# A change to a kernel

A Trainium2 kernel in raw Bass for eight cores. Each change is traced through the code before it is run; then its result is given, and at the end why.

## The inputs

From the reference program:

~~~python
D_MODEL = 1024
BATCH = 1
SEQ = 1024
DEPTH = 1
DN_HEADS = 8
DN_HEAD_DIM = 128
DN_WIDTH = DN_HEADS * DN_HEAD_DIM
CONV_K = 4
CHUNK = 64
S5_WIDTH = D_MODEL // 2
S5_GROUP = 16
S5_GROUPS = S5_WIDTH // S5_GROUP
S5_STATE = 64
EPS = 1e-6
IN_COLS = 4 * DN_WIDTH + 2 * DN_HEADS + 2 * S5_WIDTH + 2 * D_MODEL
kernel_name = 'hybrid_deltanet_s5_adaln_block'
_drawn_inputs = setup_inputs
def setup_inputs(seed: int = 0) -> dict:
    key = jax.random.key(seed)
    ks = jax.random.split(key, 24)
    nrm = jax.random.normal
    L_, D_ = DEPTH, D_MODEL
    dt_dn = jnp.exp(jax.random.uniform(ks[4], (L_, DN_HEADS), minval=np.log(1e-3), maxval=np.log(1e-1)))
    lam_re = -0.5 + 0.01 * nrm(ks[8], (L_, S5_GROUPS, S5_STATE))
    lam_im = jnp.broadcast_to(np.pi * jnp.arange(S5_STATE, dtype=jnp.float32), (L_, S5_GROUPS, S5_STATE))
    return {
        'x': nrm(ks[0], (BATCH, SEQ, D_)),
        'c': nrm(ks[1], (BATCH, D_)),
        'w_ada': nrm(ks[2], (L_, D_, 3 * D_)) * (0.5 * D_ ** -0.5),
        'b_ada': 0.01 * nrm(ks[3], (L_, 3 * D_)),
        'w_in': nrm(ks[5], (L_, D_, IN_COLS)) * D_ ** -0.5,
        'dn_conv_w': nrm(ks[6], (L_, CONV_K, 3 * DN_WIDTH)) * CONV_K ** -0.5,
        'dn_a_log': jnp.log(jax.random.uniform(ks[7], (L_, DN_HEADS), minval=1.0, maxval=16.0)),
        'dn_dt_bias': dt_dn + jnp.log(-jnp.expm1(-dt_dn)),
        'dn_norm_w': 1.0 + 0.02 * nrm(ks[9], (L_, DN_HEAD_DIM)),
        'w_proj_a': nrm(ks[10], (L_, DN_WIDTH, D_)) * DN_WIDTH ** -0.5,
        's5_lambda_re': lam_re,
        's5_lambda_im': lam_im,
        's5_log_dt': jax.random.uniform(ks[11], (L_, S5_GROUPS), minval=np.log(1e-3), maxval=np.log(1e-1)),
        's5_b_re': nrm(ks[12], (L_, S5_GROUPS, S5_STATE, S5_GROUP)) * (2 * S5_GROUP) ** -0.5,
        's5_b_im': nrm(ks[13], (L_, S5_GROUPS, S5_STATE, S5_GROUP)) * (2 * S5_GROUP) ** -0.5,
        's5_c_re': nrm(ks[14], (L_, S5_GROUPS, S5_GROUP, S5_STATE)) * S5_STATE ** -0.5,
        's5_c_im': nrm(ks[15], (L_, S5_GROUPS, S5_GROUP, S5_STATE)) * S5_STATE ** -0.5,
        's5_d': nrm(ks[16], (L_, S5_WIDTH)),
        's5_glu_w': nrm(ks[17], (L_, S5_WIDTH, S5_WIDTH)) * S5_WIDTH ** -0.5,
        's5_glu_b': 0.01 * nrm(ks[18], (L_, S5_WIDTH)),
        'w_proj_b': nrm(ks[19], (L_, S5_WIDTH, D_)) * S5_WIDTH ** -0.5,
        'w_out': nrm(ks[20], (L_, D_, D_)) * D_ ** -0.5,
        'final_norm_w': 1.0 + 0.02 * nrm(ks[21], (D_,)),
    }
def setup_inputs(seed=0):
    import zlib
    import numpy as np
    out = dict(_drawn_inputs(seed))
    spreads = {}
    factors = {'b_ada': 8.0,
     'dn_norm_w': 22.071,
     's5_lambda_re': 64.0,
     's5_lambda_im': 43.816,
     's5_log_dt': 54.088,
     's5_b_re': 54.088,
     's5_b_im': 62.424,
     's5_c_re': 54.032,
     's5_c_im': 60.472,
     's5_glu_b': 64.0,
     'final_norm_w': 7.864,
     's5_glu_w': 3.725}
    for name, (base, spread) in spreads.items():
        noise = np.random.default_rng([zlib.crc32(name.encode()), seed]).standard_normal(out[name].shape)
        drawn = base * np.exp(spread * noise) if base else spread * noise
        out[name] = __import__('jax').numpy.asarray(drawn.astype(out[name].dtype))
    for name, factor in factors.items():
        out[name] = (out[name] * factor).astype(out[name].dtype)
    return out
~~~

## The kernel

This version passes the check below. Parts that the changes do not touch are left out, as marked.

~~~python
from contextlib import ExitStack
import concourse.bass as bass
from concourse import mybir
CORES = 8
P = 128
D = 1024
T = 1024
OWN = T // CORES
HEADS, HD = 8, 128
KT = D // P
NT = T // P
HALF = T // 2
# ... lines 13 to 16 left out
CG = P // GI
STEP = 8
NCH = T // STEP
# ... lines 20 to 22 left out
CW = 512
SUB = 16
LEVELS = (None, 16, 32, 64)
NL = len(LEVELS)
NM = NL - 1
NQ, GT = 2, NT // 2
# ... lines 29 to 35 stand in the diff
OWN_TILES = CW * KT // D
OWN_BLOCKS = ["z0", "z1", "ga0", "ga1", "gb0", "gb1"]
# ... lines 38 to 41 left out
def tile_of_turn(t):
    return TILE_DN + 3 * min(t, HEADS) + OWN_TILES * len([n for n in OWN_TURN if n < t])
# ... lines 44 to 50 left out
RW, RS = 3, 3
RL = 7
TILES_S5B = range(TILE_GLU + 1, TILE_DN)
TILE_LAST = tile_of_turn(TURNS - 1)
TILES_LAST = range(TILE_LAST + RW, TILE_LAST + RW + 11)
TILES_TAIL = range(TILE_OUT, NTILES)
LO_ON_DVE = set(range(TILE_GLU + 3, TILE_DN + 2, 2)) | {TILE_GLU} | set(range(TILE_LAST + 4, TILE_OUT, 2)) | set(range(TILE_OUT + 3, NTILES, 2))
F32, F32R = mybir.dt.float32, mybir.dt.float32r
# ... lines 59 to 65 stand in the diff
            return lambda name, shape, dt=F32: c.enter_context(nc.sbuf_tensor(name, shape, dt))
        def sem(name):
            return ctx.enter_context(nc.semaphore(name))
        sb = sb_in(ctx)
        cst = sb("cst", [P, NCONST, P])
# ... lines 71 to 73 left out
        cols = sb("cols", [P, HEADS, NCOL, NT])
        hH = sb("hH", [P, KT, T], F32R)
        hL = sb("hL", [P, KT, T], F32R)
        ps = ctx.enter_context(nc.psum_tensor("ps", [P, 8, 512], F32))
        ident = cst[:, IDENT, :]
# ... lines 79 to 84 stand in the diff
                    return raw_more[tiles][t - tiles[0]]
            return raw[:, t % RW, :]
# ... lines 87 to 96 left out
        def split_hi(act, t):
            act.wait_ge(w_landed[t % RL], 16 * (t // RL + 1))
            if t >= RS:
                act.wait_ge(w_used, t - RS + 1)
            act.activation(wH[:, t % RS, :], raw_of(t), ACT.Copy).then_inc(w_hi, 1)
        def split_lo(eng, t):
            eng.wait_ge(w_hi, t + 1)
            ins = eng.tensor_tensor(wL[:, t % RS, :], raw_of(t), wH[:, t % RS, :].bitcast(F32), ALU.subtract)
# ... lines 105 to 234 left out
        with ExitStack() as c1:
# ... lines 236 to 256 left out
            def h_lo(eng, k):
                eng.wait_ge(hH_done, k + 1)
                ins = eng.tensor_tensor(hL[:, k, :], xT[:, k, :], hH[:, k, :].bitcast(F32), ALU.subtract)
# ... lines 260 to 272 left out
            dgw, tmp, w1, ksb = (ada_place[:, n * CG * P:(n + 1) * CG * P].rearrange("p (g c) -> p g c", g=CG) for n in range(4))
# ... lines 274 to 286 left out
            W = HEADS * NT
# ... lines 288 to 293 left out
            flat = lambda t: t.rearrange("p g c -> p (g c)")
# ... lines 295 to 298 left out
            tab4 = [flat(tmp[:, :, :])[:, n * 512:n * 512 + GROUPS * STEP].rearrange("p (g c) -> p g c", g=GROUPS) for n in range(2)]
# ... lines 300 to 302 left out
            names = ("s5tab", "s5_rev", "un_done", "ug_full", "ug_done", "w_ready", "wT_full", "w1_done", "X_full",
                     "own_done", "pre_done", "J_full", "state", "p_done", "K_full", "ksb_done", "ksb_d", "dg_zero", "y_full",
                     "yo_done", "ba_in", "baH_done", "baL_done", "ba_full", "ba_copied", "J_copied", "ba_t", "ba_nat", "col_act", "col_dve", "col_pe")
            (s5tab, s5_rev, un_done, ug_full, ug_done, w_ready, wT_full, w1_done, X_full, own_done, pre_done, J_full, state,
             p_done, K_full, ksb_done, ksb_d, dg_zero, y_full, yo_done, ba_in, baH_done, baL_done, ba_full, ba_copied, J_copied, ba_t, ba_nat,
             col_act, col_dve, col_pe) = (sem(n) for n in names)
# ... lines 309 to 314 stand in the diff
            v4 = lambda t: t[:, :, :].rearrange("p g (k i) -> p g k i", i=GI)
            wt2 = s5c[:, :, :, :].rearrange("p a g i -> p (a g i)").rearrange("p (g c) -> p g c", g=CG)
            Bb = lambda c, i: s5b[:, c, g8(i), :].unsqueeze(2).to_broadcast([P, CG, STEP, GI])
            Av = lambda t, i: t[:, :, g8(i)].rearrange("p k g -> p g k").unsqueeze(3).to_broadcast([P, CG, STEP, GI])
# ... lines 319 to 322 left out
            def output_powers(eng, i, step, pt):
                C = lambda c, n: s5c[:, c, g8(i), :].unsqueeze(2).to_broadcast([P, CG, n, GI])
# ... lines 325 to 330 left out
            with nc.Block() as block:
                @block.sync
                def _(sp):
# ... lines 334 to 371 left out
                    for i in range(CT):
                        sp.wait_ge(yo_done, 2 * i + 2)
                        sp.dma_start(y_dram.rearrange("(c j) x -> c j x", j=STEP)[:, :, i * P:(i + 1) * P],
# ... lines 375 to 380 stand in the diff
                    act.dma_start(bada[:, :], a["bada"]).then_inc(small_in, 16)
                    def evict_x(n):
# ... lines 383 to 385 left out
                        act.activation(xT[:, :, n * P:(n + 1) * P], ps[:, 2 * (n % 2):2 * (n % 2) + 2, :].rearrange("p a (k t) -> p (a k) t", k=4),
                                       ACT.Copy).then_inc(xT_done, 1)
# ... lines 388 to 445 left out
                    act.activation(cols[:, :, C_BETA, :], ba[:, :, 0:HEADS].rearrange("p n h -> p h n"), ACT.Tanh, scale=0.5).then_inc(col_act, 1)
                    act.wait_ge(col_dve, 1)
                    act.activation(az, az, ACT.Exp, scale=-1.0).then_inc(col_act, 1)
                    act.wait_ge(col_act, 3)
                    act.activation(az, az, ACT.Ln, bias=1.0).then_inc(col_act, 1)
                    for i in range(CT):
# ... lines 452 to 454 left out
                        for n in range(2):
                            act.activation(yo[i % NY][:, :, 4 * n:4 * n + 4, :].rearrange("c j g i -> c g j i"),
                                           ps[0:OC, 4 + 2 * (i % 2) + n, :].rearrange("c (g j i) -> c g j i", g=4, j=STEP), ACT.Copy).then_inc(yo_done, 1)
                        if i == 1:
                            split_hi(act, TILE_LATE)
# ... lines 460 to 465 stand in the diff
                    pool.wait_ge(rstd_done, 1)
# ... lines 467 to 514 left out
                def _(pe):
# ... lines 516 to 628 left out
                    pe.matmul(ps[:, 3, :], cst[:, JSWAP, :], flat(t2), start=True, stop=True).then_inc(J_full, 1)
                    pe.wait_ge(state, 10)
                    for i in range(CT):
# ... lines 632 to 634 left out
                        if i == COL_AFTER:
                            pe.wait_ge(col_dve, 3)
# ... lines 637 to 643 stand in the diff
                        dve.wait_ge(sq_done, n + 1)
                        dve.tensor_scalar(ss[:, n:n + 1], ss[:, n:n + 1], 1.0 / D, EPS, ALU.mult, ALU.add).then_inc(ms_done, 1)
                        dve.wait_ge(rstd_done, n + 2)
                        dve.tensor_scalar(xr[:, n % RX, :], xr[:, n % RX, :], rstd[:, n:n + 1], None, ALU.mult).then_inc(xn_done, 1)
                    def column_block(f):
                        m, half = ADA[f]
                        dve.wait_ge(ada_used, 2 * f + 2)
                        dve.tensor_tensor(pick[:, :, :], ps[:, 4 + f % 2, :].rearrange("p (q d) -> p q d", q=4),
                                          cst[:, IDENT:IDENT + 1, :].to_broadcast([P, 4, P]), ALU.mult).then_inc(ada_out, 1)
# ... lines 653 to 761 left out
                    for i in range(CT):
# ... lines 763 to 766 left out
                        X = ps[:, 2:4, :].rearrange("p a (g c) -> p (a g) c", g=4)
# ... lines 768 to 798 left out
                    dve.tensor_tensor(z, ba[:, :, HEADS:2 * HEADS].rearrange("p n h -> p h n"),
                                      dtb.unsqueeze(2).to_broadcast([P, HEADS, NT]), ALU.add).then_inc(ba_nat, 1)
                    dve.wait_ge(ba_nat, 2)
                    dve.scalar_tensor_tensor(fl(az), fl(z), -1.0, fl(z), ALU.mult, ALU.max).then_inc(col_dve, 1)
                    dve.wait_ge(col_act, 4)
                    dve.scalar_tensor_tensor(fl(az), fl(z), 0.0, fl(az), ALU.max, ALU.add).then_inc(col_dve, 1)
# ... lines 805 to 816 stand in the diff
        gstack.close()
        tstack = ExitStack()
        yb = sb_in(tstack)("yb", [P, D])
# ... lines 820 to 971 left out
        with ExitStack() as c5:
            s5 = sb_in(c5)
# ... lines 974 to 980 left out
            dec7 = [s5(f"dec7{n}", [P, P]) for n in range(2)]
            kn = [s5(f"kn{n}", [P, NT, P]) for n in range(2)]
            Y = [s5(f"Y{n}", [P, NT, P]) for n in range(2)]
            vb, N_, X, mb, rg = (s5(n, [P, NT, P]) for n in ("vb", "Nm", "X", "mb", "rg"))
            R = s5("R", [P, NT, P // 2])
            pick16 = s5("pick16", [P, SUB - 1, P])
            eye16 = s5("eye16", [P, SUB])
            cw = s5("cw", [P, HEADS, 3 * CONV_K])
            csc = s5("csc", [P, 2, 6, NT])
            mh = s5("mh", [P, NT])
            ssk = s5("ssk", [P, 2, NT])
            st = s5("state_", [P, P])
            rb = s5("rb", [P, P])
# ... lines 994 to 999 stand in the diff
            X16, T16, N16 = (R[:, :, n * SUB:(n + 1) * SUB] for n in range(3))
# ... lines 1001 to 1008 stand in the diff
            conv_th = {s: sem("conv_th_" + s) for s in "qkv"}
            conv_ready = {s: sem("conv_ready_" + s) for s in "qkv"}
            acc_free = [sem("acc_free0"), sem("acc_free1")]
            a_full, a_free = [sem("a_full0"), sem("a_full1")], [sem("a_free0"), sem("a_free1")]
            r_full, r_done = [sem("r_full0"), sem("r_full1")], [sem("r_done0"), sem("r_done1")]
# ... lines 1014 to 1024 stand in the diff
                fills += [OWN_BLOCKS[n] for n in blocks_of_turn(t)]
# ... lines 1026 to 1030 left out
            quad = lambda tile, g: tile[:, GT * g:GT * g + GT, :]
            odd = lambda tile, n0, n1, b: tile[:, n0:n1, :].rearrange("p n (q two b) -> p n q two b", two=2, b=b)[:, :, :, 1, :]
            bank4 = lambda b: ps[:, b, :].rearrange("p (n d) -> p n d", n=GT)
            lev_r = lambda g: ps[:, LB + g, 0:GT * P // 2].rearrange("p (n d) -> p n d", n=GT)
            lev_y = lambda g: ps[:, LB + g, GT * P // 2:GT * P].rearrange("p (n d) -> p n d", n=GT)
            KS, AP, ST, QS = (ps[:, CB, n * P:(n + 1) * P] for n in range(4))
            KQ, O2, QQ = ps[:, SB, 0:P], ps[:, SB, P:2 * P], ps[:, SB, 2 * P:2 * P + 1]
            col = lambda h, c, n: cols[:, h, c, n:n + 1]
            chunk = lambda tile, n: tile[:, n * P:(n + 1) * P]
            UNITS_HEAD = 40
# ... lines 1041 to 1046 stand in the diff
                return slot + 1 if t < HEADS else -(-units_of(t) * (slot + 1) // SLOTS)
            def own_tiles_after(t, slot):
# ... lines 1049 to 1091 left out
            def units(pe, t, u0, u1):
                own0 = UNITS_HEAD if t < HEADS else 0
                for u in range(u0, min(u1, units_of(t))):
                    if u >= own0 + KT * len(blocks_of_turn(t)):
                        projection_unit(pe, u - own0 - KT * len(blocks_of_turn(t)))
                    elif u >= own0:
# ... lines 1098 to 1100 left out
            with nc.Block() as block:
                @block.sync
                def _(sp):
                    sp.dma_start(cw[:, :, :], a["conv"]).then_inc(S["cw_in"], 16)
# ... lines 1105 to 1113 stand in the diff
                            for g in range(NQ):
                                sp.wait_ge(y_lev[g], (NL - 1) * HEADS)
                        elif t == TILES_LAST[6]:
                            for g in range(NQ):
                                sp.wait_ge(a_full[g], a_no(HEADS - 1, ST_NV) + 1)
                        elif t == TILES_LAST[8]:
                            sp.wait_ge(S["o_done"], HEADS - 1)
                        load_w(sp, t)
                @block.tensor
                def _(pe):
                    def fill_a(h, stage, g):
                        if a_no(h, stage):
                            pe.wait_ge(a_free[g], a_no(h, stage))
                        return ps[:, AB + g, :]
                    def transposes(h, stage, g, src):
                        bank = fill_a(h, stage, g)
                        for n in range(GT):
                            tr = pe.transpose(bank[:, n * P:(n + 1) * P], src(GT * g + n), ident)
                        tr.then_inc(a_full[g], 1)
                    def keys(h):
# ... lines 1134 to 1148 stand in the diff
                            for n in range(GT):
                                c = chunk(kc[h % 3], GT * g + n)
                                mm = pe.matmul(bank[:, n * P:(n + 1) * P], c, c, start=True, stop=True)
                            mm.then_inc(a_full[g], 1)
                    def substitution(h, i):
                        pe.wait_ge(S["sub_done"], SUB_STEPS * h + 1 + 2 * i)
                        if i == 0 and not h:
                            pe.wait_ge(S["cw_in"], 64)
                        if i == 0 and h >= 2:
                            pe.wait_ge(S["o_done"], h - 1)
                        pe.matmul(ps[:, SB, 0:NT * (i + 1)], pick16[:, i, :], X16[:, :, 0:i + 1], start=True, stop=True).then_inc(S["sub_full"], 1)
                    def first_level(h):
                        for g in range(NQ):
                            pe.wait_ge(x_done[g], h + 1)
                            transposes(h, ST_M1, g, lambda n: X[:, n, :])
                    def level_r(h, l):
                        b = LEVELS[l]
                        for g in range(NQ):
                            if l < NM:
# ... lines 1168 to 1174 stand in the diff
                                c = GT * g + n
                                if l < NM:
                                    mm = pe.matmul(lev_r(g)[:, n, :], mb[:, c, :], odd(Y[h % 2], c, c + 1, b)[:, 0, :, :], start=True, stop=True)
                                else:
                                    mm = pe.matmul(lev_r(g)[0:b, n, :], N_[b:P, c, 0:b], Y[h % 2][b:P, c, b:P], start=True, stop=True)
                            mm.then_inc(r_full[g], 1)
                    def level_y(h, l):
                        for g in range(NQ):
                            pe.wait_ge(r_done[g], (NL - 1) * h + l)
                            if l >= 2:
                                pe.wait_ge(a_free[g], a_no(h, ST_X1) + l - 1)
# ... lines 1186 to 1197 left out
                    def chain(h, c):
# ... lines 1199 to 1209 left out
                        elif part == 1:
# ... lines 1211 to 1213 left out
                            if n:
                                pe.wait_ge(S["rb_done"], (NT - 1) * h + n)
                            elif h:
                                pe.wait_ge(S["o1_done"], h)
                            pe.matmul(AP, Y[h % 2][:, n, :], vb[:, n, :] if n == 0 else rb[:, :], start=True, stop=True).then_inc(S["ap_full"], 1)
                        else:
                            pe.wait_ge(S["xs_done"], NT * h + n + 1)
                            if n < LAST:
                                pe.matmul(ST, kn[h % 2][:, n, :], xs[:, :], start=True, stop=True).then_inc(S["st_full"], 1)
                            else:
                                pe.matmul(QS, qc[:, :], st[:, :], start=True, stop=True).then_inc(S["kq_full"], 1)
                    def own_attention(h):
                        pe.wait_ge(S["at_done"], h + 1)
                        pe.matmul(O2, attnT[:, :], xs[:, :], start=True, stop=True).then_inc(S["o2_full"], 1)
# ... lines 1228 to 1235 stand in the diff
                            gram(t)
                            units(pe, t, 38, units_of(t))
                            continue
                        for s in range(SLOTS):
                            if b < HEADS:
                                if s < SUB - 1:
                                    substitution(b, s)
                                elif s == SUB:
                                    first_level(b)
                                elif s >= SLOT_LEVEL:
                                    (level_r, level_y)[(s - SLOT_LEVEL) % 2](b, (s - SLOT_LEVEL) // 2 + 1)
                            units(pe, t, units_after(t, s - 1), units_after(t, s))
                            if c >= 0:
# ... lines 1249 to 1256 stand in the diff
                                pe.wait_ge(S["on_done"], g + 3)
                                for k in range(GT * g, min(GT * g + GT, HEADS - 1)):
                                    tr = pe.transpose(ps[:, AB + g, k % GT * P:(k % GT + 1) * P], Oall[:, k, :], ident)
                                tr.then_inc(S["turned"], 1)
                        u = units_after(t, SLOTS - 1)
                        if t < HEADS:
# ... lines 1263 to 1269 stand in the diff
                            own_attention(c)
                        if b < HEADS:
# ... lines 1272 to 1274 left out
                def _(act):
                    def evict(h, s, half):
# ... lines 1277 to 1279 left out
                        else:
                            act.wait_ge(w_used, tile_of_turn(h) + "kqv".index(s) + 1)
# ... lines 1282 to 1289 left out
                        bank = acc_bank(name)
# ... lines 1291 to 1298 left out
                    def tanh(h, s):
                        act.wait_ge(conv_step[s], 3 * h + 3)
                        if s == "q":
                            act.activation(cin["q"][:, 0:OWN], acc_q[:, :], ACT.Tanh, scale=0.5).then_inc(conv_th[s], 1)
                        else:
                            acc = kc[h % 3] if s == "k" else vc
                            act.activation(cin[s][:, CONV_K - 1:], acc[:, :], ACT.Tanh, scale=0.5).then_inc(conv_th[s], 1)
                    def keys(h):
                        for g in range(NQ):
                            act.wait_ge(a_full[g], a_no(h, ST_NK) + 1)
                            if g == 0 and h >= 2:
                                act.wait_ge(S["st_full"], (NT - 1) * (h - 1))
                                act.wait_ge(S["c_dve"], 3 * (h - 1))
                            act.activation(quad(kn[h % 2], g), bank4(AB + g), ACT.Copy)
                            if h:
                                act.wait_ge(r_full[g], (NL - 1) * h)
                            for n in range(GT):
# ... lines 1316 to 1332 stand in the diff
                        half = int(name[-1])
                        if name[0] == "z":
                            act.activation(zraw[:, half * CW:(half + 1) * CW], acc_bank(name), ACT.Copy)
                            dst = ztan[:, half * CW:(half + 1) * CW]
                        else:
                            c0 = ("ga", "gb").index(name[:2]) * D + half * CW
                            if c0 >= D:
                                act.wait_ge(S["o_done"], HEADS - 1)
                            dst = gtan[:, c0:c0 + CW]
                        act.activation(dst, acc_bank(name), ACT.Tanh, scale=0.5).then_inc(acc_free[fill_no[name] % 2], 1)
# ... lines 1343 to 1347 left out
                    def scaled(h, n):
                        act.wait_ge(S["ap_full"], NT * h + n + 1)
                        if n < LAST:
                            act.activation(xs[:, :], AP, ACT.Copy, scale=col(h, C_ES, n)).then_inc(S["xs_done"], 1)
                        else:
                            act.activation(xs[:, :], AP, ACT.Copy).then_inc(S["xs_done"], 1)
                    def level_r(h, l):
                        for g in range(NQ):
                            act.wait_ge(r_full[g], (NL - 1) * h + l)
                            r = P if l < NM else LEVELS[l]
                            act.activation(quad(R, g)[0:r], lev_r(g)[0:r], ACT.Copy).then_inc(r_done[g], 1)
                    def level_x(h, l):
                        for g in range(NQ):
                            act.wait_ge(a_full[g], a_no(h, ST_X1) + l)
                            act.activation(quad(X, g), bank4(AB + g), ACT.Copy).then_inc(a_free[g], 1)
                    act.wait_ge(S["cw_in"], 64)
                    for t in range(TURNS):
# ... lines 1365 to 1373 stand in the diff
                            evict(t, "q", 0)
                            split_hi(act, tile + 4)
# ... lines 1376 to 1379 left out
                            for n in blocks_of_turn(t):
                                for u in range(OWN_TILES):
                                    split_hi(act, tile_of_own(n) + u + 2)
                                own(n)
                            continue
                        for s in range(SLOTS):
                            l, second = (s - SLOT_LEVEL) // 2 + 1, (s - SLOT_LEVEL) % 2
                            if b < HEADS and s >= SLOT_LEVEL and not second:
                                level_r(b, l)
                            if c >= 0 and (s + 1) % 3 == 1:
# ... lines 1390 to 1399 stand in the diff
                                elif s == SUB - 1:
                                    evict(t, "k", 1)
                                    split_hi(act, tile + 2)
                            else:
                                own_split(t, own_tiles_after(t, s - 1) if s else 0, own_tiles_after(t, s))
                            if c >= 1 and s == 0:
                                act.wait_ge(S["o_done"], c)
                                act.activation(sqj[:, :], Oall[:, c - 1, :], ACT.Square, accum_out=sso[:, c - 1:c]).then_inc(S["so_done"], 1)
                            if t == TURNS - 1 and s in (7, 8):
# ... lines 1409 to 1411 left out
                                act.activation(oT[0][:, GT * g:GT * g + n, :], bank4(AB + g)[:, 0:n, :], ACT.Copy).then_inc(S["turned_hi"], 1)
# ... lines 1413 to 1425 left out
                        if c >= 0:
                            act.wait_ge(S["kq_full"], 2 * c + 2)
                            act.activation(o1s[:, :], QS, ACT.Copy, scale=col(c, C_EG, LAST)).then_inc(S["o1_done"], 1)
                        if t < HEADS:
                            own_decay(t)
                            split_hi(act, tile + 3)
# ... lines 1432 to 1434 left out
                            split_hi(act, tile + 4)
                        else:
                            assert t < TURNS - 1 or own_tiles_after(t, SLOTS - 1) == TILE_OUT - tile - 2
                            if t == HEADS:
                                own(blocks_of_turn(t)[-1])
# ... lines 1440 to 1452 stand in the diff
                                pool.wait_ge(a_free[g], a_no(h, ST_KK) + 1)
                                if h:
                                    pool.wait_ge(r_full[g], (NL - 1) * h)
                            elif l == 1:
                                pool.wait_ge(S["n16_done"], NQ * h + g + 1)
                            else:
                                pool.wait_ge(r_full[g], (NL - 1) * h + l - 1)
                            tt(quad(mb, g), quad(N_, g), cst[:, LEVEL0 + l:LEVEL0 + l + 1, :].to_broadcast([P, GT, P]), ALU.mult).then_inc(S["mb_done"], 1)
                    def scalings(h):
                        if h >= 2:
                            pool.wait_ge(S["rb_done"], (NT - 1) * (h - 1))
                        c = lambda n: csc[:, h % 2, n, :]
                        pool.wait_ge(S["c_dve"], 3 * h + 1)
                        tt(c(RK), c(SSE), mh[:, :], ALU.pow).then_inc(S["c_pool"], 1)
                        pool.wait_ge(S["c_dve"], 3 * h + 3)
                        tt(c(C2), c(C3), cols[:, h, C_EG, :], ALU.mult).then_inc(S["c_pool"], 1)
                        pool.wait_ge(S["c_pool"], 3 * h + 2)
                        tt(c(C1), cols[:, h, C_HB, :], c(RK), ALU.mult).then_inc(S["c_pool"], 1)
                    def own_decay(h):
                        pool.wait_ge(S["dt_act"], h + 1)
                        tt(dec7[h % 2][:, :], dec7[h % 2][:, :], cst[:, LE, :], ALU.mult).then_inc(S["dt_done"], 1)
                    def query_squares(h):
                        pool.wait_ge(conv_ready["q"], h + 1)
                        if h:
                            pool.wait_ge(S["o2_full"], h)
                        tt(qsq[:, :], qc[:, :], qc[:, :], ALU.mult).then_inc(S["qsq_done"], 1)
                    pool.memset(mh[:, :], -0.5).then_inc(S["const"], 1)
                    pool.wait_ge(S["const"], 1)
                    for t in range(TURNS):
# ... lines 1482 to 1488 stand in the diff
                            split_lo(pool, tile + 4)
                            scalings(t)
                            level(t, 0)
                            for n in blocks_of_turn(t):
                                for u in range(OWN_TILES):
# ... lines 1494 to 1500 stand in the diff
                            level(t, 0)
                            scalings(t)
                            own_decay(t)
# ... lines 1504 to 1527 left out
                def _(dve):
# ... lines 1529 to 1551 left out
                    def scalings(h):
                        dve.wait_ge(a_free[1], a_no(h, ST_NK) + 1)
                        if h >= 2:
                            dve.wait_ge(S["c_pool"], 3 * (h - 1))
                        c = lambda n: csc[:, h % 2, n, :]
                        dve.tensor_scalar(c(SSE), ssk[:, h % 2, :], 4 * EPS, None, ALU.add).then_inc(S["c_dve"], 1)
                        dve.wait_ge(S["c_dve"], 3 * h + 1)
                        dve.reciprocal(c(RK2), c(SSE)).then_inc(S["c_dve"], 1)
                        dve.wait_ge(S["c_dve"], 3 * h + 2)
                        tt(c(C3), cols[:, h, C_NB, :], c(RK2), ALU.mult).then_inc(S["c_dve"], 1)
# ... lines 1562 to 1570 stand in the diff
                        dve.wait_ge(S["mb_done"], NQ * NM * h + g + 1)
                        dve.tensor_reduce(quad(N16, g), quad(mb, g).rearrange("p n (q i) -> p n i q", i=SUB), AX, ALU.add).then_inc(S["n16_done"], 1)
                    def blocks_inverse(h):
                        dve.wait_ge(S["n16_done"], NQ * (h + 1))
                        dve.tensor_copy(X16[:, :, :], eye16[:, :].unsqueeze(1).to_broadcast([P, NT, SUB])).then_inc(S["sub_done"], 1)
                    def substitution(h, i):
# ... lines 1577 to 1580 left out
                        tt(T16[:, :, 0:i + 1], row, N16[:, :, i:i + 1].to_broadcast([P, NT, i + 1]), ALU.mult).then_inc(S["sub_done"], 1)
# ... lines 1582 to 1590 left out
                    def level_y(h, l):
                        for g in range(NQ):
                            dve.wait_ge(y_lev[g], (NL - 1) * h + l)
                            dve.wait_ge(a_free[g], a_no(h, ST_M1) + 1)
                            if l > 1:
                                dve.wait_ge(y_done[g], (NL - 1) * h + l - 1)
                            r = P if l < NM else LEVELS[l]
                            yv = quad(Y[h % 2], g).rearrange("p n (q two b) -> p (n q) two b", two=2, b=LEVELS[l])[0:r, :, 1, :]
                            tt(yv, yv, lev_y(g).rearrange("p n (q b) -> p (n q) b", b=LEVELS[l])[0:r], ALU.add).then_inc(y_done[g], 1)
                    def chain(h, c):
                        n, part = c // 3, c % 3
                        if part == 0:
                            dve.wait_ge(S["ks_full"], (NT - 1) * h + n)
                            dve.wait_ge(a_free[n // GT], a_no(h, ST_NV) + 1)
# ... lines 1605 to 1611 stand in the diff
                            dve.wait_ge(S["st_full"], (NT - 1) * h + n + 1)
                            if n == 0:
                                if h:
                                    dve.wait_ge(S["kq_full"], 2 * h)
                                dve.tensor_copy(st[:, :], ST).then_inc(S["s_done"], 1)
                            else:
                                dve.wait_ge(S["s_done"], (NT - 1) * h + n)
                                dve.scalar_tensor_tensor(st[:, :], st[:, :], col(h, C_EGL, n), ST, ALU.mult, ALU.add).then_inc(S["s_done"], 1)
                    def done_heads(s):
# ... lines 1621 to 1630 left out
                        elif s in (4, 5):
                            dve.wait_ge(S["ro_done"], 1)
                            dve.wait_ge(S["on_done"], 2)
                            for k in range(GT * (s - 4), min(GT * (s - 3), heads)):
                                ins = dve.scalar_tensor_tensor(Oall[:, k, :], Oall[:, k, :], ro[:, k:k + 1], zraw[:, k * HD:(k + 1) * HD],
# ... lines 1636 to 1722 left out
        with ExitStack() as c7:
# ... lines 1724 to 1741 left out
            bank4 = lambda b: ps[:, b, :].rearrange("p (n d) -> p n d", n=KT // 2)
            LH = HEADS - 1
            half = lambda n: slice(n * CW, (n + 1) * CW)
            quad = lambda t, n: t[:, n * KT // 2:(n + 1) * KT // 2, :]
            with nc.Block() as block:
# ... lines 1747 to 1754 left out
                def _(pe):
# ... lines 1756 to 1763 left out
                    for n in range(2):
                        pe.wait_ge(Z["mg_done"], 2 * n + 2)
                        for k in range(KT // 2):
                            col = n * CW + k * P
# ... lines 1768 to 1841 left out
def _layout(i):
# ... lines 1843 to 1863 left out
    col = lambda v: v.reshape(-1, P).T
# ... lines 1865 to 1867 left out
    cst = [p_ == f_, p_ <= f_, p_ > f_, p_ >= 0 * f_, 1.0 * (p_ == f_ + PS) - 1.0 * (p_ + PS == f_)]
# ... lines 1869 to 1896 left out
    for core in range(CORES):
# ... lines 1898 to 1904 left out
def kernel(**inputs):
# ... lines 1906 to 1908 left out
    nc = _bacc.Bacc("TRN2", target_bir_lowering=False, num_devices=1)
    maps = _layout(inputs)
# ... lines 1911 to 1916 stand in the diff
~~~

## The check

Each version is built for the chip and then run in the instruction-level simulator with its race detector on. The run must end, and the outputs must be finite and agree with the reference within bounds. A version can fail by a data race, a semaphore race, a deadlock, NaN or inf, wrong values, a read of memory that it has not written, or a refusal by the build. The simulator fills memory that was never written with NaN and refuses most reads of bytes that still belong to an earlier tile.

## Change 1, to the kernel above

~~~diff
--- before.py
+++ after.py
@@ -29,7 +29,7 @@
 SHIFT, SCALE, GATE = range(3)
 IDENT, LE, GT_, ONES, JSWAP, BLOCKS, LEVEL0 = range(7)
 NCONST = LEVEL0 + NL
-C_G, C_BETA, C_EG, C_ES, C_EGL, C_NB, C_HB = range(7)
+C_NG, C_BETA, C_EG, C_ES, C_EGL, C_NB, C_HB = range(7)
 NCOL = 7
 TILE_U, TILE_ZB, TILE_GLU, TILE_PB = 0, 4, 8, 10
 TILE_DN = 14
@@ -59,7 +59,7 @@
 ACT = mybir.ActivationFunctionType
 ALU = mybir.AluOpType
 AX = mybir.AxisListType.X
-def build_program(nc, a, out, y_dram):
+def build_program(nc, a, out, y_dram, g_dram):
     ctx = ExitStack()
     with ctx:
         def sb_in(c):
@@ -79,6 +79,7 @@
         w_landed = [sem(f"w_landed{n}") for n in range(RL)]
         w_hi, w_lo, w_lo_dve, w_used = sem("w_hi"), sem("w_lo"), sem("w_lo_dve"), sem("w_used")
         raw_more = {}
+        g_stored = sem("g_stored")
         def raw_of(t):
             for tiles in (TILES_S5B, TILES_LAST, TILES_TAIL):
                 if t in tiles:
@@ -309,6 +310,7 @@
             TILE_LATE = TILE_ZB + RW - 1
             taps_at = [ksb, raw_of(TILE_LATE).rearrange("p (g c) -> p g c", g=CG)]
             NK = len(taps_at)
+            g_rows = ksb[0:W, 0, :]
             dg_in = [sem(f"dg_in{n}") for n in range(NK)]
             y_stored = [sem(f"y_stored{n}") for n in range(NY)]
             g8 = lambda i: slice(i * CG, (i + 1) * CG)
@@ -375,6 +377,7 @@
                                      yo[i % NY].rearrange("c j g i -> c j (g i)")).then_inc(y_stored[i % NY], 16)
                     for n in range(NY):
                         sp.wait_ge(y_stored[n], 16 * CT // NY)
+                    sp.wait_ge(g_stored, 16)
                 @block.scalar
                 def _(act):
                     act.dma_start(cT[:, :], a["cT"]).then_inc(small_in, 16)
@@ -460,6 +463,9 @@
                         if i == COL_AFTER:
                             act.wait_ge(col_pe, 1)
                             act.activation(ex3.rearrange("p a b -> p (a b)"), ps[:, 3, 0:3 * HEADS * NT], ACT.Exp).then_inc(col_act, 1)
+                            act.activation(g_rows, ps[0:W, 3, 3 * W:3 * W + P], ACT.Copy).then_inc(col_act, 1)
+                            act.wait_ge(col_act, 6)
+                            act.dma_start(g_dram, g_rows).then_inc(g_stored, 16)
                 @block.gpsimd
                 def _(pool):
                     pool.memset(mhalf[:, :], -0.5).then_inc(rstd_done, 1)
@@ -637,7 +643,8 @@
                             gg = g.rearrange("p h n -> p (h n)")
                             pe.matmul(ps[:, 3, 0:W], cst[:, LE, :], gg, start=True, stop=True)
                             pe.matmul(ps[:, 3, W:2 * W], cst[:, GT_, :], gg, start=True, stop=True)
-                            pe.matmul(ps[:, 3, 2 * W:3 * W], cst[:, ONES, :], gg, start=True, stop=True).then_inc(col_pe, 1)
+                            pe.matmul(ps[:, 3, 2 * W:3 * W], cst[:, ONES, :], gg, start=True, stop=True)
+                            pe.matmul(ps[0:W, 3, 3 * W:3 * W + P], gg, cst[:, LE, :], start=True, stop=True).then_inc(col_pe, 1)
                 @block.vector
                 def _(dve):
                     def normalise(n):
@@ -805,12 +812,13 @@
                     dve.wait_ge(col_dve, 2)
                     dve.scalar_tensor_tensor(g, az, -1.0,
                                              ea.unsqueeze(2).to_broadcast([P, HEADS, NT]), ALU.mult, ALU.mult).then_inc(col_dve, 1)
-                    dve.wait_ge(col_dve, 3)
-                    dve.tensor_copy(cols[:, :, C_G, :], g).then_inc(col_dve, 1)
                     dve.tensor_scalar(cols[:, :, C_BETA, :], cols[:, :, C_BETA, :], 1.0, 0.5, ALU.add, ALU.mult).then_inc(col_dve, 1)
-                    dve.wait_ge(col_dve, 5)
+                    dve.wait_ge(col_dve, 4)
                     dve.tensor_scalar(cols[:, :, C_HB, :], cols[:, :, C_BETA, :], 0.5, None, ALU.mult).then_inc(col_dve, 1)
                     dve.tensor_scalar(cols[:, :, C_NB, :], cols[:, :, C_BETA, :], -1.0, None, ALU.mult).then_inc(col_dve, 1)
+                    dve.wait_ge(col_pe, 1)
+                    g_cols = ps[:, 3, 0:W].rearrange("p (h n) -> p h n", n=NT)
+                    dve.tensor_scalar(cols[:, :, C_NG, :], g_cols, -1.0, None, ALU.mult).then_inc(col_dve, 1)
                     dve.wait_ge(col_act, 5)
                     for n, c in enumerate((C_EG, C_ES, C_EGL)):
                         dve.tensor_copy(cols[:, :, c, :], ex3[:, n, :].rearrange("p (h n) -> p h n", n=NT)).then_inc(col_dve, 1)
@@ -994,6 +1002,7 @@
             xs = s5("xs", [P, P])
             o1s = s5("o1s", [P, P])
             sqj = s5("sqj", [P, P])
+            og = s5("og", [P, P])
             flat = lambda t: t[:, :, :].rearrange("p n d -> p (n d)")
             raw_more[TILES_LAST] = [flat(rg), kc[2][:, :], cin["k"][:, 0:D], flat(N_), flat(X), flat(mb), vc[:, :], cin["v"][:, 0:D],
                                     flat(Y[0]), flat(kn[0]), kc[0][:, :]]
@@ -1001,8 +1010,8 @@
             attnT = qsq
             SSE, RK, RK2, C1, C3, C2 = range(6)
             SOFF = {"q": 0, "k": CONV_K, "v": 2 * CONV_K}
-            names = ("cw_in", "halo", "const", "rg_done", "mb_done", "c_dve", "c_pool", "ks_full", "rb_done", "ap_full", "xs_done", "st_full",
-                     "s_done", "kq_full", "at_done", "o1_done", "o2_full", "o_done", "dt_full", "dt_act", "dt_done",
+            names = ("cw_in", "halo", "const", "rg_in", "rg_done", "mb_done", "c_dve", "c_pool", "ks_full", "rb_done", "ap_full", "xs_done", "st_full",
+                     "s_done", "kq_full", "at_done", "o1_done", "o2_full", "o_done", "dt_act", "dt_done",
                      "qsq_done", "half_full", "n16_done", "sub_full", "sub_done", "so_done", "den_done", "ro_done", "on_done", "turned", "turned_hi", "turned_lo")
             S = {n: sem("dn_" + n) for n in names}
             conv_step = {s: sem("conv_step_" + s) for s in "qkv"}
@@ -1014,11 +1023,11 @@
             y_lev, y_done = [sem("y_lev0"), sem("y_lev1")], [sem("y_done0"), sem("y_done1")]
             x_done = [sem("x_done0"), sem("x_done1")]
             AB, LB, SB, CB = 2, 4, 6, 7
-            ST_D, ST_NK, ST_KK, ST_M1, ST_X1, ST_X2, ST_NV = range(7)
+            ST_NK, ST_KK, ST_M1, ST_X1, ST_X2, ST_NV = range(6)
             def a_no(h, stage):
                 if stage <= ST_KK:
-                    return stage + (7 * h - 1 if h else 0)
-                return 3 + 7 * h + stage - ST_M1 + (3 if stage == ST_NV and h + 1 < HEADS else 0)
+                    return stage + (6 * h - 1 if h else 0)
+                return 2 + 6 * h + stage - ST_M1 + (2 if stage == ST_NV and h + 1 < HEADS else 0)
             fills = []
             for t in range(TURNS):
                 fills += [f"k{t}_0", f"k{t}_1", f"q{t}", f"v{t}_0", f"v{t}_1"] if t < HEADS else []
@@ -1041,6 +1050,7 @@
             SUB_STEPS = 1 + 2 * (SUB - 1)
             units_of = lambda t: (UNITS_HEAD if t < HEADS else 0) + KT * len(blocks_of_turn(t)) + (2 * (HEADS - 1) if t == TURNS - 1 else 0)
             SLOT_LEVEL = SUB + 1
+            DECAY_SLOT = 4
             SLOTS = SLOT_LEVEL + 2 * (NL - 1)
             LAST = NT - 1
             def units_after(t, slot):
@@ -1105,9 +1115,19 @@
                     sp.dma_start(eye16[:, :], a["eye16"]).then_inc(S["cw_in"], 16)
                     sp.dma_start(pick16[:, :, :], a["pick16"]).then_inc(S["cw_in"], 16)
                     sp.dma_start(nw[:, :], a["normw"]).then_inc(S["cw_in"], 16)
+                    def load_decay(h):
+                        if h:
+                            for g in range(NQ):
+                                sp.wait_ge(a_free[g], a_no(h - 1, ST_KK) + 1)
+                        sp.dma_start(flat(rg), g_dram[h * NT:(h + 1) * NT, :].rearrange("n t -> (n t)").unsqueeze(0).to_broadcast([P, T])).then_inc(S["rg_in"], 16)
+                    load_decay(0)
                     for t in range(TILE_DN + RW, TILE_OUT):
+                        for h in range(1, HEADS):
+                            if t == tile_of_turn(h + 1) + 2:
+                                load_decay(h)
                         if t == TILES_LAST[0]:
-                            sp.wait_ge(S["dt_full"], HEADS)
+                            for g in range(NQ):
+                                sp.wait_ge(a_free[g], a_no(HEADS - 1, ST_KK) + 1)
                             sp.wait_ge(conv_ready["k"], HEADS)
                             sp.wait_ge(S["o_done"], HEADS - 2)
                         elif t == TILES_LAST[3]:
@@ -1134,15 +1154,6 @@
                         pe.wait_ge(conv_ready["k"], h + 1)
                         for g in range(NQ):
                             transposes(h, ST_NK, g, lambda n: chunk(kc[h % 3], n))
-                    def decay(h):
-                        pe.wait_ge(S["rg_done"], h + 1)
-                        for g in range(NQ):
-                            bank = fill_a(h, ST_D, g)
-                            pe.matmul(bank, cst[:, LE, :], quad(rg, g).rearrange("p n d -> p (n d)"), start=True, stop=True).then_inc(a_full[g], 1)
-                    def own_decay(h):
-                        if h:
-                            pe.wait_ge(y_done[1], (NL - 1) * h)
-                        pe.matmul(ps[:, LB + 1, 0:P], rg[:, NT - 1, :], cst[:, LE, :], start=True, stop=True).then_inc(S["dt_full"], 1)
                     def gram(h):
                         for g in range(NQ):
                             bank = fill_a(h, ST_KK, g)
@@ -1168,7 +1179,6 @@
                                 pe.wait_ge(S["mb_done"], NQ * NM * h + NQ * l + g + 1)
                             if l == 1:
                                 pe.wait_ge(a_free[g], a_no(h, ST_M1) + 1)
-                                pe.wait_ge(S["dt_act"], h + 1)
                             else:
                                 pe.wait_ge(y_done[g], (NL - 1) * h + l - 1)
                             for n in range(GT):
@@ -1228,8 +1238,6 @@
                     for t in range(TURNS):
                         b, c = t - 1, t - 2
                         if t == 0:
-                            decay(t)
-                            own_decay(t)
                             units(pe, t, 0, 32)
                             keys(t)
                             units(pe, t, 32, 38)
@@ -1249,8 +1257,6 @@
                                 chain(c, s + 1)
                             if b < HEADS and s >= SLOT_LEVEL and (s - SLOT_LEVEL) % 2 and s < SLOTS - 1:
                                 level_x(b, (s - SLOT_LEVEL) // 2 + 1)
-                            if t < HEADS and s == SLOTS - 3:
-                                decay(t)
                             if t == TURNS - 1 and s in (6, 7):
                                 g = s - 6
                                 pe.wait_ge(a_free[g], a_no(HEADS - 1, ST_NV) + 1)
@@ -1263,7 +1269,6 @@
                             keys(t)
                             units(pe, t, u, u + 5)
                             gram(t)
-                            own_decay(t)
                             units(pe, t, u + 5, u + 9)
                             u += 9
                         if c >= 0:
@@ -1316,17 +1321,20 @@
                                 c = GT * g + n
                                 sq = act.activation(mb[:, c, :], ps[:, AB + g, n * P:(n + 1) * P], ACT.Square, accum_out=ssk[:, h % 2, c:c + 1])
                             sq.then_inc(a_free[g], 1)
-                    def decay(h):
-                        for g in range(NQ):
-                            act.wait_ge(a_full[g], a_no(h, ST_D) + 1)
-                            if h:
-                                act.wait_ge(r_full[g], (NL - 1) * h)
-                            act.activation(quad(N_, g), bank4(AB + g), ACT.Exp).then_inc(a_free[g], 1)
+                    def decay_offset(h, n):
+                        if n == 0:
+                            act.wait_ge(S["rg_in"], 16 * (h + 1))
+                        elif n == LAST:
+                            act.wait_ge(S["dt_done"], 2 * h + 1)
+                        act.activation(rg[:, n, :], rg[:, n, :], ACT.Relu, bias=col(h, C_NG, n)).then_inc(S["rg_done"], 1)
+                    def decay(h, g):
+                        act.wait_ge(S["rg_done"], (NT + NQ) * h + NT + g)
+                        act.activation(quad(rg, g), quad(rg, g), ACT.Exp, scale=-1.0).then_inc(S["rg_done"], 1)
                     def own_decay(h):
-                        act.wait_ge(S["dt_full"], h + 1)
+                        act.wait_ge(S["dt_done"], 2 * h + 1)
                         if h >= 2:
                             act.wait_ge(S["at_done"], h - 1)
-                        act.activation(dec7[h % 2][:, :], ps[:, LB + 1, 0:P], ACT.Exp).then_inc(S["dt_act"], 1)
+                        act.activation(dec7[h % 2][:, :], og[:, :], ACT.Exp).then_inc(S["dt_act"], 1)
                     def own(block_no):
                         name = OWN_BLOCKS[block_no]
                         act.wait_ge(w_used, tile_of_own(block_no) + OWN_TILES)
@@ -1365,9 +1373,12 @@
                         b, c = t - 1, t - 2
                         tile = tile_of_turn(t)
                         if t == 0:
-                            decay(t)
+                            split_hi(act, tile + 2)
+                            for n in range(NT):
+                                decay_offset(t, n)
+                            for g in range(NQ):
+                                decay(t, g)
                             own_decay(t)
-                            split_hi(act, tile + 2)
                             evict(t, "k", 0)
                             evict(t, "k", 1)
                             split_hi(act, tile + 3)
@@ -1390,10 +1401,12 @@
                                 scaled(c, (s + 1) // 3)
                             if b < HEADS and s >= SLOT_LEVEL and second and l < NL - 1:
                                 level_x(b, l)
+                            if t < HEADS and DECAY_SLOT <= s < DECAY_SLOT + NT:
+                                decay_offset(t, s - DECAY_SLOT)
+                            elif t < HEADS and s in (DECAY_SLOT + NT, DECAY_SLOT + NT + 1):
+                                decay(t, s - DECAY_SLOT - NT)
                             if t < HEADS and s == SLOTS - 3:
                                 tanh(t, "k")
-                            if t < HEADS and s == SLOTS - 1:
-                                decay(t)
                             if t < HEADS:
                                 if s == 9:
                                     evict(t, "k", 0)
@@ -1440,13 +1453,11 @@
                 @block.gpsimd
                 def _(pool):
                     tt = pool.tensor_tensor
-                    def log_decay(h):
+                    def own_offset(h):
+                        pool.wait_ge(S["rg_in"], 16 * (h + 1))
                         if h:
-                            for g in range(NQ):
-                                pool.wait_ge(a_full[g], a_no(h - 1, ST_D) + 1)
-                            pool.wait_ge(S["dt_full"], h)
-                        tt(rg[:, :, :], cst[:, GT_:GT_ + 1, :].to_broadcast([P, NT, P]),
-                           cols[:, h, C_G, :].unsqueeze(2).to_broadcast([P, NT, P]), ALU.mult).then_inc(S["rg_done"], 1)
+                            pool.wait_ge(S["dt_act"], h)
+                        pool.tensor_scalar(og[:, :], rg[:, LAST, :], col(h, C_NG, LAST), 0.0, ALU.add, ALU.min).then_inc(S["dt_done"], 1)
                     def level(h, l):
                         for g in range(NQ):
                             if l == 0:
@@ -1482,7 +1493,7 @@
                         b = t - 1
                         tile = tile_of_turn(t)
                         if t == 0:
-                            log_decay(t)
+                            own_offset(t)
                             split_lo(pool, tile + 2)
                             own_decay(t)
                             split_lo(pool, tile + 3)
@@ -1494,7 +1505,7 @@
                                     split_lo(pool, tile_of_own(n) + u + 2)
                         elif t < HEADS:
                             level(b, 1)
-                            log_decay(t)
+                            own_offset(t)
                             split_lo(pool, tile + 2)
                             for l in range(2, NM):
                                 level(b, l)
@@ -1562,9 +1573,12 @@
                     def system(h, g):
                         dve.wait_ge(S["c_dve"], 3 * h + 3)
                         dve.wait_ge(a_full[g], a_no(h, ST_KK) + 1)
+                        dve.wait_ge(S["rg_done"], (NT + NQ) * h + NT + g + 1)
+                        if h:
+                            dve.wait_ge(r_full[g], (NL - 1) * h)
                         for n in range(GT):
                             c = GT * g + n
-                            ins = dve.scalar_tensor_tensor(N_[:, c, :], N_[:, c, :], csc[:, h % 2, C3, c:c + 1], ps[:, AB + g, n * P:(n + 1) * P],
+                            ins = dve.scalar_tensor_tensor(N_[:, c, :], rg[:, c, :], csc[:, h % 2, C3, c:c + 1], ps[:, AB + g, n * P:(n + 1) * P],
                                                            ALU.mult, ALU.mult)
                         ins.then_inc(a_free[g], 1)
                     def blocks_system(h, g):
@@ -1605,7 +1619,7 @@
                             dve.scalar_tensor_tensor(rb[:, :], KS, csc[:, h % 2, C2, n:n + 1], vb[:, n, :], ALU.mult, ALU.add).then_inc(S["rb_done"], 1)
                             if n == LAST:
                                 dve.wait_ge(S["kq_full"], 2 * h + 1)
-                                dve.wait_ge(S["dt_done"], h + 1)
+                                dve.wait_ge(S["dt_done"], 2 * h + 2)
                                 dve.tensor_copy(ssq[:, h:h + 1], QQ)
                                 tt(attnT[:, :], KQ, dec7[h % 2][:, :], ALU.mult).then_inc(S["at_done"], 1)
                         elif part == 2 and n < LAST:
@@ -1911,6 +1925,7 @@
     aps = {n: nc.dram_tensor(f"in_{n}_dram", v.shape, mybir.dt.from_np(v.dtype), kind="ExternalInput").ap() for n, v in maps[0].items()}
     out = nc.dram_tensor("out_0_dram", (OWN, D), F32, kind="ExternalOutput").ap()
     y_dram = nc.dram_tensor("y_scratch", (OWN, S5W), F32, kind="Internal").ap()
-    build_program(nc, aps, out, y_dram)
+    g_dram = nc.dram_tensor("g_scratch", (HEADS * NT, P), F32, kind="Internal").ap()
+    build_program(nc, aps, out, y_dram, g_dram)
     r = _run(nc, [{f"in_{n}_dram": v for n, v in m.items()} for m in maps], core_ids=list(range(CORES)))
     return np.concatenate([r.results[c]["out_0_dram"] for c in range(CORES)])[None]
~~~

### Trace

1. The hunks, in order.
- `C_G` becomes `C_NG`, the same column index 0.
- `g_dram` (64 x 128, Internal) and semaphore `g_stored` are new. `g_rows = ksb[0:64, 0, :]`.
- SP waits for `g_stored` at the end of block one.
- ACT copies `ps[0:64, 3, 192:320]` to `g_rows`, then stores it.
- PE adds a fourth matmul in bank 3. DVE drops the `C_G` copy and writes `C_NG` from `ps[:, 3, 0:64]`.
- `og` (512 bytes per partition) is added. `dt_full` goes and `rg_in` comes.
- `a_no` counts six stages per head.
- SP gains `load_decay`. PE loses both decay matmuls and the `dt_act` wait.
- ACT gains `decay_offset` and a new `decay`. Pool gets `own_offset`.
- DVE `system` reads `rg` and writes `N_`. The `dt_done` target becomes 2h+2.

2. Algebra. The old product LE.T @ (GT_·g) is G[s]−G[t] for s≥t and 0 otherwise, and Exp follows. The new row is gg.T @ LE = G[t], and `C_NG` is −(LE.T @ g) = −G[s]. `Relu(G[t]−G[s])` is G[t]−G[s] for s≥t, because g is negative and G falls, and 0 for s<t. Exp with scale −1.0 gives the same matrix. The own block was G[t]−G[s] for t≥s and is now `min(G[t]−G[s], 0)`, the same; the LE mask still follows. The values agree.

3. Layout. `gg` has free order h*8+n, so row h*8+n of `g_dram` holds chunk n of head h. The rows h*8 to h*8+7 flatten to 1024 contiguous floats, broadcast into `flat(rg)` [128, 1024]. Shapes match, and a repeated DMA source is allowed.

4. The new matmul: M=64, N=128, columns 192 to 319 of 512, within one bank. It has start=True. Does that destroy the first three results? The Trainium skill page on PSUM says the flag clears bits and not data, and none of the earlier products accumulates later. `col_pe` rises on the last of the four, and matmuls complete in order.

5. Column counts. ACT: the wait for 3 before Ln puts Ln at 4, Exp of `ex3` at 5 and the row copy at 6; `act.wait_ge(col_act, 6)` precedes the store. DVE: `g` is 3, beta 4, and the HB and NB writes wait for 4. PE still waits for 3. DVE now waits for `col_pe` 1, but it already waited for `col_act` 5, which itself needed `col_pe`, so no cycle is added.

6. Bank 3 readers. After `col_pe` 1, ACT reads columns 0:192 and 192:320 while DVE reads 0:64, with nothing ordering the two engines. The skill page counts two readers of one bank and quadrant as a collision on silicon. Both are reads, so no bytes race. Whether the simulator's detector reports two readers is not shown. This stays open.

7. `ksb` reuse. ACT writes `g_rows` after `col_pe`. The tap uses of `ksb` and `COL_AFTER` are left out. The other tap buffer, `raw_of(TILE_LATE)`, is already a weight slot split at `i == 1`, which suggests the taps are drained by then. The store is closed before the block ends by `sp.wait_ge(g_stored, 16)`, so neither the closing of `ksb` nor the later read of `g_dram` overtakes it.

8. `a_no`. Head 0: NK 0, KK 1, M1 2, X1 3, X2 4. Then NK(1)=5, KK(1)=6, NV(0)=2+0+3+2=7, M1(1)=8. Last: NK(7)=41, KK(7)=42, NV(6)=43, M1(7)=44, X1 45, X2 46, NV(7)=47. Dense and in PE order.

9. `rg_done` per head is 10: eight offsets and two Exps. `decay(h, 0)` waits for 10h+8 and `decay(h, 1)` for 10h+9; DVE `system(h, g)` waits for 10h+9+g. For h=0, g=1 that is 10, the second Exp. ACT alone increments it.

10. `dt_done` is raised by Pool alone: 2h+1 by `own_offset`, 2h+2 by `own_decay`. ACT overwrites `rg[:, 7, :]` only after 2h+1, so Pool reads the raw row first. `og` is rewritten only after `dt_act` h. DVE takes dec7 after 2h+2.

11. Reuse of `rg`. `load_decay(h)` waits on both `a_free` counts of KK(h−1), raised by DVE after its last `rg` read. That read follows ACT's Exps, which follow Pool's read. TILES_LAST[0] waits for KK(7) in the same way. `rg` is clear.

12. Can SP be too late, with ACT slot 4 of turn h blocked? For h=1, the trigger is tile_of_turn(2)+2. Turns 1 to 7 show only three head tiles each (their units fit UNITS_HEAD, and own splits sit in turn 0 and in the `else` for t≥HEADS), so the preceding load is tile1+4, needing the split of tile1+1. Turn 0 ends with exactly that: tile+4, or the last own tile u+2. For a middle h=4, the split of tile4+1 is turn 3's tile+4. For h=7 it is the same with turn 6. The KK(h−1) wait needs `system(h-1)`, whose gram closes turn h−1. Pool's `own_offset(h)` comes before its split of tile+2, which the trigger does not need. No cycle.

13. `N_` was written by ACT after `r_full`; DVE now carries `r_full[g] ≥ 3h` itself. Pool's mask reads of `N_` come before that through `mb_done`. This closes.

14. Two of the removed waits on PE: `y_done[1] ≥ 3h` and `dt_act`. Could `level_r(h, 1)` overwrite a `lev_y` bank that DVE still reads for head h−1? `first_level` waits for `x_done[g] ≥ h+1`, which follows head h's substitution on DVE's strict FIFO queue, behind `level_y(h-1)`. Its reads are over. ACT no longer reads bank LB+1 for own decay, so `dt_act` guards nothing there.

15. Operands: Pool reads only SBUF, with a [P,1] scalar; ACT bias is a [P,1] column. `og` adds 512 bytes; the total cannot be formed. Semaphores grow by one net.

16. Weighing. Counts, values and orders close. The riskiest new access is the DMA into `rg`, closed by `sp.wait_ge(a_free[g], a_no(h - 1, ST_KK) + 1)`. The residue is the unordered pair of bank 3 readers, then the unseen `ksb` use and space. The forecast is that the version passes, with a bank conflict report as the main alternative.

Verdict before the run: it passes the check (chance of passing: 66 in 100).

### Result

The version failed with a data race.

~~~text
PsumBankConflict: PSUM bank conflict (core 0): Activation READ(ps) and the earlier DVE READ(ps) both use PSUM bank 3, partitions 0-31, and nothing orders them: the earlier instruction is DVE instruction #285 and engine Activation is only synchronized with DVE instructions through #281.
Prior Instruction I-1627 : DVE TensorScalarPtr wait:S[col_pe]>=1 out=[dt.float32@cols_set:[[448, 128], [56, 8], [1, 8]]] in=[dt.float32@ps_set+1536:[[4096, 128], [1, 64]], -1] op0=AluOpType.mult reverse0=False op1=AluOpType.bypass reverse1=False apply_transpose=False is_tensor_scalar_addr=False is_scalar_tensor_tensor=False is_tensor_tensor_scan=False negate_second_output=False  update:S[col_dve]++1
Current Instruction I-345 : ACT Activation wait:S[col_pe]>=1 out=[dt.float32@xr_set+1344:[[3072, 128], [1, 192]]] in=[dt.float32@ps_set+1536:[[4096, 128], [1, 192]], 0, 1, 0] func=ActivationFunctionType.Exp  update:S[col_act]++1
~~~

## Trying a fix

Step 6 left this open: DVE #285 reads bank 3 columns 0:64 for `C_NG`, ACT I-345 reads 0:192, and both wait only for `col_pe` 1. The row Copy reads that bank too, so DVE must start after `col_act` 6, which covers both ACT reads.

~~~diff
--- before.py
+++ after.py
@@ -817,8 +817,7 @@
                     dve.tensor_scalar(cols[:, :, C_HB, :], cols[:, :, C_BETA, :], 0.5, None, ALU.mult).then_inc(col_dve, 1)
                     dve.tensor_scalar(cols[:, :, C_NB, :], cols[:, :, C_BETA, :], -1.0, None, ALU.mult).then_inc(col_dve, 1)
-                    dve.wait_ge(col_pe, 1)
+                    dve.wait_ge(col_act, 6)
                     g_cols = ps[:, 3, 0:W].rearrange("p (h n) -> p h n", n=NT)
                     dve.tensor_scalar(cols[:, :, C_NG, :], g_cols, -1.0, None, ALU.mult).then_inc(col_dve, 1)
-                    dve.wait_ge(col_act, 5)
                     for n, c in enumerate((C_EG, C_ES, C_EGL)):
                         dve.tensor_copy(cols[:, :, c, :], ex3[:, n, :].rearrange("p (h n) -> p h n", n=NT)).then_inc(col_dve, 1)
~~~

Both ACT reads of bank 3 finish before `col_act` reaches 6, and ACT's Exp itself waited for `col_pe`, so the DVE read follows them and the matmuls. Neither ACT instruction waits on a later DVE count, so no cycle appears in the printed lines. The run stopped early, so a fault in the reuse of `ksb`, a later write to bank 3 in left-out lines, or the block with the new `rg` order may still be hidden. Passing is somewhat more likely than not. Chance of passing: 69 in 100.

The patched version passed the check.

The run confirms that waiting for `col_act` 6 closes the conflict and that the feared faults in `ksb`, bank 3 or `rg` were not reported; the patched version was not run on a chip. It cures the fault and keeps the whole change. It gives up the overlap of the `C_NG` read with ACT's Exp and row copy, and the `ex3` copies now follow the row copy too. The printed code shows no second place to mend.

## Why change 1 failed

The rule that decides the case is in the PSUM page of the Trainium skill: two engines on one bank and quadrant must be ordered, reads against reads included. Before the change the printed DVE tail took its values from SBUF, those of `ex3` after `col_act` 5, and had no read of bank 3 to order.

On a chip. If the two reads overlap, the page gives `PSUM_COLLISION`, status 1004 and mostly wrong data for the readers (this kernel was not run on a chip).

The trace in hindsight. Step 6 found the unordered pair, named the collision rule and left the point open. Its remark "Both are reads, so no bytes race" is true, but the rule does not turn on bytes, so the suspicion should have decided the verdict.

Step 5 is true as an argument about deadlock: the DVE queue had to wait for `col_act` 5, and so for `col_pe`, before the change as well. It orders nothing for the new read, because in the changed code that wait comes after the `C_NG` instruction. Step 16 erred in its weighing: it kept the unordered pair as a residue and forecast a pass.

The patched version passed, so the `ksb` use and the space that step 16 also left open brought no second fault in the check.

To carry over. When a change gives a second engine a read of a PSUM bank that another engine already reads, look for a wait between the two readers themselves. A shared wait on the producer orders neither against the other. Each of the other engine's accesses to that bank in the same quadrants must be ordered before or after the new read.
